# A change to a kernel

A Trainium2 kernel in Tile. Each change is traced through the code before it is run; then its result is given, and at the end why.

## The inputs

From the reference program:

~~~python
D_MODEL = 1024
BATCH = 1
SEQ = 256
DEPTH = 2
N_BRANCH = 4
BRANCH_W = D_MODEL // 4
POOL_WINDOWS = (2, 4, 8, 16)
POOL_GW = BRANCH_W // len(POOL_WINDOWS)
CONV_W = 3
DA_HEADS = 4
DA_HEAD_DIM = BRANCH_W // (2 * DA_HEADS)
DA_V_DIM = 2 * DA_HEAD_DIM
ROPE_THETA = 10000.0
Q_BLOCK = 128
SG_CHUNK = 128
SG_GROUPS = 4
SG_GW = BRANCH_W // SG_GROUPS
N_GROUPS = 4
EXPERTS_PER_GROUP = 4
N_EXPERTS = N_GROUPS * EXPERTS_PER_GROUP
TOP_K = 2
EXPERT_HIDDEN = 256
IN_COLS = BRANCH_W + 3 * BRANCH_W + 3 * BRANCH_W + 2 * BRANCH_W + N_BRANCH * D_MODEL
LN_EPS = 1e-5
NEG_INF = -1e30
DEEPNORM_ALPHA = (2 * DEPTH) ** 0.25
DEEPNORM_BETA = (8 * DEPTH) ** -0.25
kernel_name = 'hybrid_gated_pool_conv_diffattn_sgmlp_hmoe'
_drawn_inputs = setup_inputs
def setup_inputs(seed: int = 0) -> dict:
    key = jax.random.key(seed)
    ks = jax.random.split(key, 32)
    f32 = jnp.float32
    L = DEPTH
    def nrm(k, shape, scale):
        return jax.random.normal(k, shape, f32) * scale
    return {
        'x': nrm(ks[0], (BATCH, SEQ, D_MODEL), 1.0),
        'w_in': nrm(ks[1], (L, D_MODEL, IN_COLS), D_MODEL ** -0.5),
        'pool_w': nrm(ks[2], (L, len(POOL_WINDOWS), POOL_GW, POOL_GW), POOL_GW ** -0.5),
        'pool_scale': 1.0 + nrm(ks[3], (L, BRANCH_W), 0.02),
        'conv_w': nrm(ks[4], (L, CONV_W, BRANCH_W), CONV_W ** -0.5),
        'lam_q1': nrm(ks[5], (L, DA_HEAD_DIM), 0.1),
        'lam_k1': nrm(ks[6], (L, DA_HEAD_DIM), 0.1),
        'lam_q2': nrm(ks[7], (L, DA_HEAD_DIM), 0.1),
        'lam_k2': nrm(ks[8], (L, DA_HEAD_DIM), 0.1),
        'subln_g': 1.0 + nrm(ks[9], (L, DA_V_DIM), 0.02),
        'sg_ln_g': 1.0 + nrm(ks[10], (L, BRANCH_W), 0.02),
        'sg_ln_b': nrm(ks[11], (L, BRANCH_W), 0.02),
        'sg_w': nrm(ks[12], (L, SG_GROUPS, SG_CHUNK, SG_CHUNK), SG_CHUNK ** -0.5),
        'sg_b': 1.0 + nrm(ks[13], (L, SG_GROUPS, SG_CHUNK), 0.02),
        'w_branch': nrm(ks[14], (L, N_BRANCH, BRANCH_W, D_MODEL), BRANCH_W ** -0.5),
        'w_o': nrm(ks[15], (L, D_MODEL, D_MODEL), D_MODEL ** -0.5 * DEEPNORM_BETA),
        'ln1_g': 1.0 + nrm(ks[16], (L, D_MODEL), 0.02),
        'ln1_b': nrm(ks[17], (L, D_MODEL), 0.02),
        'w_rg': nrm(ks[18], (L, D_MODEL, N_GROUPS), D_MODEL ** -0.5),
        'b_rg': nrm(ks[19], (L, N_GROUPS), 0.01),
        'w_re': nrm(ks[20], (L, N_GROUPS, D_MODEL, EXPERTS_PER_GROUP), D_MODEL ** -0.5),
        'b_re': nrm(ks[21], (L, N_GROUPS, EXPERTS_PER_GROUP), 0.01),
        'w_gate': nrm(ks[22], (L, N_EXPERTS, D_MODEL, EXPERT_HIDDEN), D_MODEL ** -0.5),
        'w_up': nrm(ks[23], (L, N_EXPERTS, D_MODEL, EXPERT_HIDDEN), D_MODEL ** -0.5),
        'w_down': nrm(ks[24], (L, N_EXPERTS, EXPERT_HIDDEN, D_MODEL), EXPERT_HIDDEN ** -0.5 * DEEPNORM_BETA),
        'ln2_g': 1.0 + nrm(ks[25], (L, D_MODEL), 0.02),
        'ln2_b': nrm(ks[26], (L, D_MODEL), 0.02),
    }
def setup_inputs(seed=0):
    import zlib
    import numpy as np
    out = dict(_drawn_inputs(seed))
    spreads = {}
    factors = {'pool_scale': 8.0,
     'lam_q1': 3.562,
     'lam_k1': 3.184,
     'lam_q2': 3.397,
     'lam_k2': 6.155,
     'subln_g': 7.321,
     'sg_ln_g': 31.405,
     'sg_ln_b': 29.984,
     'sg_b': 21.436,
     'b_rg': 6.313,
     'b_re': 25.624}
    for name, (base, spread) in spreads.items():
        noise = np.random.default_rng([zlib.crc32(name.encode()), seed]).standard_normal(out[name].shape)
        drawn = base * np.exp(spread * noise) if base else spread * noise
        out[name] = __import__('jax').numpy.asarray(drawn.astype(out[name].dtype))
    for name, factor in factors.items():
        out[name] = (out[name] * factor).astype(out[name].dtype)
    return out
~~~

## The kernel

This version passes the check below. Parts that the changes do not touch are left out, as marked.

~~~python
import math
from contextlib import ExitStack
import numpy as np
import concourse.bass as bass
import concourse.tile as tile
from concourse import mybir
from concourse._compat import with_exitstack
F32 = mybir.dt.float32
F32R = mybir.dt.float32r
BF16 = mybir.dt.bfloat16
I32 = mybir.dt.int32
AF = mybir.ActivationFunctionType
OP = mybir.AluOpType
AX = mybir.AxisListType
L = 2
S = 256
D = 1024
P = 128
KD = D // P
ALPHA = (2 * L) ** 0.25
EPS = 1e-5
NU = 81
SCALE = 32 ** -0.5
RAW = 4
# ... lines 25 to 34 stand in the diff
B_N = 916
def unit_names():
    n = [("p", c) for c in ("u", "vv", "v", "q", "k", "pool", "gb", "gc", "h")]
    for half in range(2):
        for bi, br in enumerate((0, 1, 3, 2)):
            n += [("t", br, half, 0), ("t", br, half, 1)]
            if bi % 2 == 0:
                n.append(("b", br, {0: 1, 3: 2}[br], half))
    n += [("o", kh, half) for kh in range(2) for half in range(2)]
    n += [("g", e, kh) if kh < 2 else ("d", e) for e in range(NE) for kh in range(3)]
    return n
@with_exitstack
def trunk(ctx: ExitStack, tc: tile.TileContext, x, xT, wu, rows, brow, lnp, cst, ut, out):
    nc = tc.nc
    V, A, G, T = nc.vector, nc.scalar, nc.gpsimd, nc.tensor
    dp = ctx.enter_context(tc.tile_pool(name="dp", bufs=1, space=bass.MemoryType.DRAM))
    x2d = dp.tile([P, 2, D], F32, name="x2d")
    cp = ctx.enter_context(tc.tile_pool(name="cp", bufs=1))
    raw_p = ctx.enter_context(tc.tile_pool(name="raw", bufs=RAW))
    sp_p = ctx.enter_context(tc.tile_pool(name="sp", bufs=SPL))
# ... lines 55 to 62 stand in the diff
        uid[0] += 1
# ... lines 64 to 76 stand in the diff
        def __init__(self, l, i, pieces=1, raw=None):
            self.raw = raw if raw is not None else raw_p.tile([P, 2048], F32, tag="raw", name=nm("raw"))
            for q in range(pieces):
# ... lines 80 to 90 stand in the diff
            w = 1024 // k
            hi, lo = self.half(q)
            return [(hi[:, i * w:(i + 1) * w], lo[:, i * w:(i + 1) * w]) for i in range(k)]
    def load_xT():
        xr = raw_p.tile([P, 2048], F32, tag="raw", name=nm("xr"))
        thi = big.tile([P, KD, S], F32R, tag="thi", name=nm("thi"))
        tlo = big.tile([P, KD, S], F32R, tag="tlo", name=nm("tlo"))
        for q in range(2):
            nc.sync.dma_start(xr[:, q * 1024:(q + 1) * 1024], xT[:, q * 1024:(q + 1) * 1024])
            split(xr[:, q * 1024:(q + 1) * 1024].rearrange("p (k t) -> p k t", t=S),
                  thi[:, q * 4:q * 4 + 4, :], tlo[:, q * 4:q * 4 + 4, :])
        return thi, tlo
    first = load_xT()
# ... lines 104 to 107 left out
    cs = cp.tile([P, C_N], F32, name="cs")
    nc.sync.dma_start(cs, cst)
    utb = cp.tile([P, 2, P], BF16, name="utb")
    nc.sync.dma_start(utb, ut)
    oneb = cp.tile([P, P], BF16, name="oneb")
    G.memset(oneb, 1.0)
    onef = cp.tile([P, P], F32, name="onef")
# ... lines 115 to 121 stand in the diff
    rev = cs[:, C_REV:C_REV + 4]
    down15 = cs[:, C_15:C_15 + 16]
# ... lines 124 to 129 stand in the diff
        y = sm.tile([P, n], F32, tag=tag + "y", name=nm("y"))
        V.tensor_scalar(y.bitcast(I32), v.bitcast(I32), -0.5, 1597463007.0, op0=OP.mult, op1=OP.add)
        hv = sm.tile([P, n], F32, tag=tag + "hv", name=nm("hv"))
        V.tensor_scalar(hv, v, -0.5, None, op0=OP.mult)
        for _ in range(3):
            a = sm.tile([P, n], F32, tag=tag + "a", name=nm("a"))
# ... lines 136 to 140 left out
            y2 = sm.tile([P, n], F32, tag=tag + "y2", name=nm("y2"))
            V.scalar_tensor_tensor(y2, a, 1.5, y, op0=OP.add, op1=OP.mult)
            y = y2
        return y
    def three(ps, pairs, first=True, last=True):
        n = len(pairs) * 3
        i = 0
        for ah, al, bh, bl in pairs:
# ... lines 149 to 160 stand in the diff
            V.bn_stats(st[:, i, :], s_)
        mv = sm.tile([P, 2], F32, tag=tag + "mv", name=nm("mv"))
        V.bn_aggr(mv, st)
        return mv, rstd_of(mv[:, 1:2], 1, tag)
    def manual():
        return tc.manual_schedule(engines={mybir.EngineType.PE, mybir.EngineType.Activation, mybir.EngineType.DVE})
    HS = [slice(0, 512), slice(512, 1024)]
    def load_norm(l, i):
        r = []
        for j in range(2):
            r.append(mp.tile([P, D], F32, tag="gate", bufs=2, name=nm("lnp")))
            nc.sync.dma_start(r[j], lnp[l, i + j].partition_broadcast(P))
        return r
    def residual(x1, t, half, ps):
        V.scalar_tensor_tensor(x1[:, t, HS[half]], x1[:, t, HS[half]], ALPHA, ps, op0=OP.mult, op1=OP.add)
    def tr4(src, t, half):
        tp = psums()
        for k in range(4):
            T.transpose(tp[:, k * P:(k + 1) * P], src[:, t, (half * 4 + k) * P:(half * 4 + k + 1) * P], ident)
# ... lines 180 to 182 left out
    def row_to_parts(src, hi, lo, t, half):
        d = (slice(None), slice(half * 4, half * 4 + 4), slice(t * P, (t + 1) * P))
        split(tr4(src, t, half), hi[d], lo[d])
    class Norm:
        def __init__(self, st):
            t_ = lambda s_, w=1: sm.tile([P, w], F32, tag="ln" + s_, name=nm("n" + s_))
            self.mv = t_("mv", 2)
            V.bn_aggr(self.mv, st)
            self.v, self.y, self.hv, self.nmu, self.a = t_("v"), t_("y"), t_("hv"), t_("nmu"), t_("a")
            V.tensor_scalar(self.v, self.mv[:, 1:2], EPS, None, op0=OP.add)
            V.tensor_scalar(self.y.bitcast(I32), self.v.bitcast(I32), -0.5, 1597463007.0, op0=OP.mult, op1=OP.add)
            V.tensor_scalar(self.hv, self.v, -0.5, None, op0=OP.mult)
            V.tensor_scalar(self.nmu, self.mv[:, 0:1], -1.0, None, op0=OP.mult)
        def newton(self):
            V.scalar_tensor_tensor(self.a, self.y, self.hv[:, 0:1], self.y, op0=OP.mult, op1=OP.mult)
            V.scalar_tensor_tensor(self.y, self.a, 1.5, self.y, op0=OP.add, op1=OP.mult)
        def all(self):
            for _ in range(3):
# ... lines 201 to 208 stand in the diff
        def __init__(self, nrm, sw, lg, t):
            self.nrm, self.sw, self.lg, self.t = nrm, sw, lg, t
        def new(self, s_, shape, dt=F32):
            return sm.tile([P] + shape, dt, tag="r" + s_, name=nm("r" + s_))
        def first(self, s_, src, w):
            m = self.new("m" + s_, [w])
            V.tensor_reduce(m, src, axis=AX.X, op=OP.max)
            yield
            c = self.new("c" + s_, [w, 4])
            V.tensor_tensor(c, src, m[:, :, None].to_broadcast([P, w, 4]), op=OP.is_equal)
# ... lines 219 to 251 left out
        def gate(self):
# ... lines 253 to 266 left out
            dn = self.new("dn", [1])
# ... lines 268 to 271 left out
            V.reciprocal(dn, dn)
# ... lines 273 to 275 left out
            V.tensor_scalar(self.g16, g.rearrange("p a b -> p (a b)"), dn[:, 0:1], None, op0=OP.mult)
# ... lines 277 to 280 left out
            V.tensor_tensor(self.gh[:, :, 1], self.g16, f32(self.gh[:, :, 0]), op=OP.subtract)
            yield
    def step(gen, n=1):
        for _ in range(n):
            next(gen, None)
    def finish(*gens):
# ... lines 287 to 316 stand in the diff
        nc.sync.dma_start(x1, x_in)
        gb1 = load_norm(l, 0)
# ... lines 319 to 340 stand in the diff
                else:
                    r = None if i % AHEAD < RAW else sp_p.tile([P, 2048], F32, tag="sp", name=nm("wr"))
                    us.append(Unit(l, FIRST_E + 3 * feed[i][0] + feed[i][1], raw=r))
        def raw(e, j):
            look(at[e, j] + AHEAD)
# ... lines 346 to 355 stand in the diff
        def logits(lg, t, ks):
            for k in ks:
                T.matmul(lg, rT[:, k, tks[t]], wg[:, k, 0:20], start=(k == 0), stop=(k == KD - 1))
        Q = [mp.tile([P, NE, CAP], F32R, tag="qk", bufs=2, name=nm("Q")) for _ in range(2)]
        rts = [None, None]
        def rank(t):
            rk = psums()[:, :16]
            if t == 1:
                T.matmul(rk, oneb, rts[0].sel.rearrange("p g e -> p (g e)"), start=True, stop=False)
            T.matmul(rk, utb[:, 0, :], rts[t].sel.rearrange("p g e -> p (g e)"), start=(t == 0), stop=True)
            rts[t].slot(rk)
        def slots(t, e0, n):
# ... lines 368 to 393 stand in the diff
            out_part(0, 0, 1)
            out_part(0, 1, 0)
            res(0, 0, st[0])
            out_part(0, 1, 1)
            row_to_channels(x1, rT, 0, 0)
            res(0, 1, st[0])
# ... lines 400 to 406 stand in the diff
            r0 = rts[0] = Router(n0, sw, lg0, 0)
# ... lines 408 to 428 stand in the diff
            n1.all()
            r1 = rts[1] = Router(n1, sw, lg1, 1)
            c1 = r1.choose()
            n1.norm(x1[:, 1, HS[0]])
            step(c1, 3)
            n1.norm(x1[:, 1, HS[1]])
            step(c1, 3)
# ... lines 436 to 456 stand in the diff
                for j in range(2):
# ... lines 458 to 464 stand in the diff
                V.max(top, key)
                V.tensor_copy(topi, top)
                V.tensor_scalar(ei, topi, 15, None, op0=OP.bitwise_and)
                V.tensor_scalar(ei, ei, -3, 45 + l * NU + FIRST_E, op0=OP.mult, op1=OP.add)
            def spare(i, base, q, gt):
                oh = sm.tile([P, 16], F32, tag="oh", name=nm("oh"))
                V.tensor_scalar(oh, key, top[:, i:i + 1], None, op0=OP.is_equal)
                for t in range(2):
                    sg = sm.tile([P, 2], F32, tag="osg", name=nm("osg"))
                    for j, v in enumerate((rts[t].s16, rts[t].g16)):
                        m = sm.tile([P, 16], F32, tag="om", name=nm("om"))
                        V.tensor_tensor(m, v, oh, op=OP.mult)
                        V.tensor_reduce(sg[:, 0:1] if j == 0 else gt[:, t:t + 1], m, axis=AX.X, op=OP.add)
                    V.tensor_scalar(q[t].rearrange("p (j s) -> p j s", j=2),
                                    iota[:, None, base:base + CAP].to_broadcast([P, 2, CAP]), sg[:, 0:1], None, op0=OP.is_equal)
            def fetch(i, ww, wd):
                eu = nc.values_load(ei[0:1, i:i + 1], engines=(mybir.EngineType.SP,), min_val=l * NU + FIRST_E,
                                    max_val=l * NU + FIRST_E + 45)
                for j, w in enumerate((ww[:, 0:2048], ww[:, 2048:4096], wd)):
                    nc.sync.dma_start(w, wu[bass.ds(eu + j, 1)].rearrange("a p c -> p (a c)"))
            def gu(p, kh, ps):
                w = [raw(2 * p + j, kh) for j in range(2)]
                for k in range(4):
                    for j in range(2):
                        c = (p % 4) * P + j * CAP
                        T.matmul(ps[j * CAP:(j + 1) * CAP, :], xg[p // 4][:, 4 * kh + k, c:c + CAP],
                                 w[j][:, k * 512:(k + 1) * 512], start=(kh == 0 and k == 0), stop=(kh == 1 and k == 3))
            def down(p, aT, pd):
                w = [raw(2 * p + j, 2) for j in range(2)]
                for half in range(2):
                    for k in range(2):
                        for j in range(2):
# ... lines 497 to 553 stand in the diff
            fq = [oo[:, 768 + t * P:768 + (t + 1) * P] for t in range(2)]
            fg = oo[:, 1024:1026]
            spare(0, CAP, fq, fg)
            ww = mp.tile([P, 4096], F32, tag="T16b", name=nm("ow"))
            wd = big.tile([P, 2048], F32, tag="thi", name=nm("od"))
# ... lines 559 to 657 stand in the diff
                    T.matmul(ps[j * CAP:(j + 1) * CAP, 0:256].rearrange("p (g c) -> p g c", g=2), xs[:, k, :], wv[:, k, j],
# ... lines 659 to 668 stand in the diff
                             start=(k == 0), stop=(k == 1))
            yy = parts_of(pd)
# ... lines 671 to 681 stand in the diff
                chunk(i, base)
                if i == 0 and base + CAP < S:
                    past(base + CAP, 0)
                if i + 1 < 2 * S // (base + 1):
                    past(base, i + 1)
        past(CAP, 0)
    def layer(l, x_in, thi, tlo, last, early):
# ... lines 689 to 696 left out
        tks = [slice(0, P), slice(P, 2 * P)]
        merged = big.tile([P, 2, D], F32, tag="acc", name=nm("acc"))
        mhi = mlo = None
        if True:
            us = [unit() for _ in range(2)]
            rw = big.tile([P, W_N], F32, tag="rw", name=nm("rw"))
# ... lines 703 to 705 left out
            misc = big.tile([P, 2048], F32, tag="xtok", name=nm("misc"))
# ... lines 707 to 709 left out
            for t in range(2):
                for i in range(2):
                    ps = psum()[:, :256]
                    for q in range(2):
                        three(ps, [(thi[:, 4 * q + k, tks[t]], tlo[:, 4 * q + k, tks[t]], *w) for k, w in enumerate(us[i].views(q, 4))],
                              first=(q == 0), last=(q == 1))
# ... lines 716 to 718 left out
            for q in range(2):
                for t in range(2):
                    three(pv[t], [(thi[:, 4 * q + k, tks[t]], tlo[:, 4 * q + k, tks[t]], *w) for k, w in enumerate(u.views(q, 4))],
                          first=(q == 0), last=(q == 1))
# ... lines 723 to 744 left out
            yhl = mp.tile([P, 2, 4, 2, S], F32R, tag="T16b", name=nm("yhl"))
            yh = [yhl[:, 0, b_] for b_ in range(4)]
            yl = [yhl[:, 1, b_] for b_ in range(4)]
            scr = mp.tile([P, 2 * 1024 + 4 * 272 * 2], F32, tag="T16a", name=nm("scr"))
# ... lines 749 to 755 left out
            for name in ("q", "k"):
                res = proj_ch()
                src = mp.tile([P, 2, S], F32, tag="qk", bufs=2, name=nm("qk"))
# ... lines 759 to 781 left out
            for t in range(2):
                nk = (t + 1) * P
                po = psums()[:, :256]
                for hp in range(2):
# ... lines 786 to 810 left out
                    tp = psums().rearrange("p (h k) -> p h k", h=2)[:, :, :nk]
# ... lines 812 to 814 left out
                    aT = mp.tile([P, 2, 256], F32, tag="aT", bufs=2, name=nm("aT"))[:, :, :nk]
# ... lines 816 to 821 left out
                sq = mp.tile([P, 256], F32, tag="yc", bufs=2, name=nm("sq"))
# ... lines 823 to 826 left out
                yc = mp.tile([P, 256], F32, tag="yc", bufs=2, name=nm("yc"))
# ... lines 828 to 830 left out
                tp = psums()
                for j in range(2):
                    T.transpose(tp[:, j * P:(j + 1) * P], yc[:, j * P:(j + 1) * P], ident)
                split(tp[:, :256].rearrange("p (j q) -> p j q", j=2), yh[2][:, :, tks[t]], yl[2][:, :, tks[t]])
            PADW = 16
            W1 = S + PADW
            res = proj_ch()
            ap_ = ct()
            G.memset(ap_[:, :, :PADW], 0.0)
            for j in range(2):
                A.copy(ap_[:, j, PADW:], res[j])
            s2 = ct()
            G.memset(s2[:, :, 0:1], 0.0)
            V.tensor_tensor(s2[:, :, 1:], ap_[:, :, 1:], ap_[:, :, :W1 - 1], op=OP.add)
            s4 = ct()
            G.memset(s4[:, :, 0:2], 0.0)
            V.tensor_tensor(s4[:, :, 2:], s2[:, :, 2:], s2[:, :, :W1 - 2], op=OP.add)
            s8 = ct()
            V.tensor_tensor(s8[:, 1, 4:], s4[:, 1, 4:], s4[:, 1, :W1 - 4], op=OP.add)
# ... lines 850 to 859 stand in the diff
                T.matmul(pp[:, j, :], rw[:, W_PW + j * P:W_PW + (j + 1) * P], dd[:, j, :], start=True, stop=True)
            dq = s8[:, :, :S]
            for j in range(2):
                A.mul(dq[:, j, :], pp[:, j, :], rw[:, W_PS + j:W_PS + j + 1])
            split(dq, yh[0], yl[0])
            gbt = ct()[:, :, :S]
            gct = ct()[:, :, :S]
            res = proj_ch()
            for j in range(2):
                A.copy(gbt[:, j, :], res[j])
            res = proj_ch()
            for j in range(2):
                A.copy(gct[:, j, :], res[j])
            res = proj_ch()
            z = ct()
            G.memset(z[:, :, 0:2], 0.0)
            for j in range(2):
                V.tensor_tensor(z[:, j, 2:2 + S], res[j], gct[:, j, :], op=OP.mult)
# ... lines 878 to 887 left out
            for t in range(2):
                vv = uv[:, t, 256:]
                mv, rs = stats([vv], "sgl", 256)
                vn = mp.tile([P, 256], F32, tag="yc", bufs=2, name=nm("vn"))
                V.scalar_tensor_tensor(vn, vv, mv[:, 0:1], bc[:, B_SG:B_SG + 256], op0=OP.subtract, op1=OP.mult)
                V.scalar_tensor_tensor(vn, vn, rs[:, 0:1], bc[:, B_SBB:B_SBB + 256], op0=OP.mult, op1=OP.add)
                pg = psums()[:, :256]
                yd = mp.tile([P, 256], F32, tag="yc", bufs=2, name=nm("yd"))
# ... lines 896 to 902 left out
                tp = psums()
# ... lines 904 to 906 left out
            for half in range(2):
                wb = None
                for bi, br in enumerate((0, 1, 3, 2)):
                    g_ = mp.tile([P, 2, 512], F32, tag="gate", bufs=2, name=nm("gate"))
                    pg = [psum(), psum()]
                    for kh in range(2):
                        u = unit()
                        for q in range(2):
                            k0 = kh * 4 + q * 2
                            for t in range(2):
                                three(pg[t], [(thi[:, k0 + k, tks[t]], tlo[:, k0 + k, tks[t]], *w) for k, w in enumerate(u.views(q, 2))],
                                      first=(k0 == 0), last=(k0 == 6))
# ... lines 919 to 930 left out
                if half == 0:
                    mhl = mp.tile([P, 2, KD, S], F32R, tag="T16a", name=nm("mhl"))
                    mhi, mlo = mhl[:, 0], mhl[:, 1]
                for t in range(2):
                    tp = psums()
# ... lines 936 to 938 left out
                    split(tp.rearrange("p (k c) -> p k c", k=4), mhi[d], mlo[d])
            return tail(l, x_in, mhi, mlo, rw, wg, sw, unit, last)
    xt, (thi, tlo) = x, first
    for l in range(L):
        r = layer(l, xt, thi, tlo, l == L - 1, early)
        if r is not None:
            xt, thi, tlo, early = r
def constants():
    c = np.zeros((P, C_N), np.float32)
    half = 16
    inv = (np.float32(10000.0) ** (-np.arange(half, dtype=np.float32) / np.float32(half))).astype(np.float32)
    ang = (np.arange(S, dtype=np.float32)[:, None] * inv[None, :]).astype(np.float32)
    co = np.cos(ang.astype(np.float64)).astype(np.float32).T
    si = np.sin(ang.astype(np.float64)).astype(np.float32).T
    c[:, C_COS:C_COS + 256] = np.tile(co, (8, 1))
    c[:, C_SIN:C_SIN + 256] = np.tile(np.concatenate([-si, si], 0), (4, 1))
    i = np.arange(P)
    t = np.arange(S)
# ... lines 957 to 964 stand in the diff
        c[b * 32 + (r + 16) % 32, C_PERM + p] = 1.0
    c[:, C_ID:C_ID + 128] = np.eye(P)
    c[:, C_REV:C_REV + 4] = [4, 3, 2, 1]
    c[:, C_15:C_15 + 16] = 15 - np.arange(16)
    u = np.zeros((P, 2, P), np.float32)
    u[:, 0] = i[:, None] < i[None, :]
    u[:, 1] = np.where(i[:, None] >= i[None, :], 0.0, -1e30)
    import ml_dtypes
    u = u.astype(ml_dtypes.bfloat16)
    return c, u
COLS = {"pool": 0, "gb": 256, "gc": 512, "h": 768, "q": 1024, "k": 1280, "v": 1536, "u": 1792, "vv": 2048}
def kernel(**inputs):
    import concourse.bacc as bacc
    from concourse.bass_utils import run_bass_kernel_spmd
    I = {k: np.asarray(v) for k, v in inputs.items()}
    f = np.float32
# ... lines 981 to 1046 left out
~~~

## The check

Each version is built for the chip and then run in the instruction-level simulator with its race detector on. The run must end, and the outputs must be finite and agree with the reference within bounds. A version can fail by a data race, a semaphore race, a deadlock, NaN or inf, wrong values, a read of memory that it has not written, or a refusal by the build. The simulator fills memory that was never written with NaN and refuses most reads of bytes that still belong to an earlier tile. Tile gives a tile its slot at its first write; tiles of one tag take their slots in the order in which the code first writes them, while other ready work may be reordered; a deadlock over slots is found when the kernel is built.

## Change 1, to the kernel above

~~~diff
--- before.py
+++ after.py
@@ -25,10 +25,11 @@
 SPL = 8
 CAP = 64
 NE = 16
+NP = NE // 2
 AHEAD = RAW + SPL
 FIRST_E = 33
-C_COS, C_SIN, C_RC, C_IOTA, C_PERM, C_ID, C_REV, C_15 = 0, 256, 512, 1024, 1280, 1408, 1536, 1540
-C_N = 1556
+C_COS, C_SIN, C_RC, C_IOTA, C_PERM, C_ID, C_REV, C_15 = 0, 256, 512, 544, 800, 928, 1056, 1060
+C_N = 1076
 W_PS, W_CW, W_SB, W_R, W_WS, W_PW, W_G1, W_B1 = 0, 2, 8, 12, 172, 684, 940, 948
 W_N = 956
 B_SUB, B_SG, B_SBB, B_R, B_LAM = 0, 256, 512, 768, 788
@@ -55,8 +56,8 @@
     mp = ctx.enter_context(tc.tile_pool(name="mp", bufs=1))
     big = ctx.enter_context(tc.tile_pool(name="big", bufs=1))
     sm = ctx.enter_context(tc.tile_pool(name="sm", bufs=2))
-    ps_mm = ctx.enter_context(tc.tile_pool(name="ps_mm", bufs=3, space=bass.MemoryType.PSUM))
-    ps_dn = ctx.enter_context(tc.tile_pool(name="ps_dn", bufs=3, space=bass.MemoryType.PSUM))
+    ps_mm = ctx.enter_context(tc.tile_pool(name="ps_mm", bufs=4, space=bass.MemoryType.PSUM))
+    ps_dn = ctx.enter_context(tc.tile_pool(name="ps_dn", bufs=2, space=bass.MemoryType.PSUM))
     ps_sm = ctx.enter_context(tc.tile_pool(name="ps_sm", bufs=2, space=bass.MemoryType.PSUM))
     uid = [0]
     def nm(s):
@@ -64,13 +65,15 @@
         return f"{s}{uid[0]}"
     def f32(ap):
         return ap.bitcast(F32)
-    def split(src, hi, lo):
+    def split(src, hi, lo, eng=V):
         A.copy(hi, src)
-        V.tensor_tensor(lo, src, f32(hi), op=OP.subtract)
+        eng.tensor_tensor(lo, src, f32(hi), op=OP.subtract)
     def psum():
         return ps_mm.tile([P, 512], F32, tag="mm", name=nm("mm"))
+    def psumd():
+        return ps_dn.tile([P, 512], F32, tag="dn", name=nm("dn"))
     def psum2():
-        return [ps_dn.tile([P, 512], F32, tag="dn", name=nm("dn")) for _ in range(2)]
+        return [psumd(), psumd()]
     def psums():
         return ps_sm.tile([P, 512], F32, tag="sm", name=nm("ps"))
     class Unit:
@@ -80,11 +83,11 @@
                 c = slice(q * 2048 // pieces, (q + 1) * 2048 // pieces)
                 nc.sync.dma_start(self.raw[:, c], wu[l * NU + i][:, c])
             self.parts = {}
-        def half(self, q):
+        def half(self, q, eng=V):
             if q not in self.parts:
                 hl = sp_p.tile([P, 2, 1024], F32R, tag="sp", name=nm("sp"))
                 hi, lo = hl[:, 0], hl[:, 1]
-                split(self.raw[:, q * 1024:(q + 1) * 1024], hi, lo)
+                split(self.raw[:, q * 1024:(q + 1) * 1024], hi, lo, eng)
                 self.parts[q] = (hi, lo)
             return self.parts[q]
         def views(self, q, k):
@@ -115,7 +118,7 @@
     G.memset(onef, 1.0)
     cos = cs[:, C_COS:C_COS + 256]
     sin = cs[:, C_SIN:C_SIN + 256]
-    rc = cs[:, C_RC:C_RC + 512].rearrange("p (j t) -> p j t", j=2)
+    rc = cs[:, C_RC:C_RC + 32].rearrange("p (j t) -> p j t", j=2)
     iota = cs[:, C_IOTA:C_IOTA + 256]
     perm = cs[:, C_PERM:C_PERM + 128]
     ident = cs[:, C_ID:C_ID + 128]
@@ -124,6 +127,8 @@
     identb = cp.tile([P, P], BF16, name="identb")
     G.tensor_copy(identb, ident)
     maskb = utb[:, 1, :]
+    idr = cp.tile([P, P], F32R, name="idr")
+    G.tensor_copy(idr, ident)
     def rstd_of(var, n, tag):
         v = sm.tile([P, n], F32, tag=tag + "v", name=nm("v"))
         V.tensor_scalar(v, var, EPS, None, op0=OP.add)
@@ -149,12 +154,6 @@
             for a, b in ((ah, bh), (al, bh), (ah, bl)):
                 T.matmul(ps, a, b, start=(first and i == 0), stop=(last and i == n - 1))
                 i += 1
-    def halves(src, dst_of, t, after):
-        for q in range(2):
-            tp = psums()
-            for k in range(4):
-                T.transpose(tp[:, k * P:(k + 1) * P], src[:, t, (q * 4 + k) * P:(q * 4 + k + 1) * P], ident)
-            after(q, tp.rearrange("p (k c) -> p k c", k=4))
     def stats(src, tag, w):
         st = sm.tile([P, len(src), 6], F32, tag=tag + "st", name=nm("st"))
         for i, s_ in enumerate(src):
@@ -201,8 +200,8 @@
                 self.newton()
         def norm(self, xs):
             V.tensor_scalar(xs, xs, self.mv[:, 0:1], self.y[:, 0:1], op0=OP.subtract, op1=OP.mult)
-        def scale(self, xs, g):
-            return V.scalar_tensor_tensor(xs, xs, self.mv[:, 0:1], g, op0=OP.subtract, op1=OP.mult)
+        def scale(self, xs, g, src):
+            return V.scalar_tensor_tensor(xs, src, self.mv[:, 0:1], g, op0=OP.subtract, op1=OP.mult)
         def shift(self, xs, b):
             return V.scalar_tensor_tensor(xs, xs, self.y[:, 0:1], b, op0=OP.mult, op1=OP.add)
     class Router:
@@ -287,30 +286,21 @@
         left = list(gens)
         while left:
             left = [g for g in left if next(g, left) is not left]
-    def expert_act(ps, gate, si=None):
-        if si is None:
-            si = mp.tile([P, 256], F32, tag="yc", bufs=2, name=nm("si"))
+    def expert_act(ps, gate):
+        si = mp.tile([P, 256], F32, tag="yc", bufs=2, name=nm("si"))
         A.activation(si, ps[:, 0:256], AF.Silu)
         V.scalar_tensor_tensor(si, ps[:, 256:512], gate, si, op0=OP.mult, op1=OP.mult)
         return si
-    def expert_act_T(si, aT=None, tp=None):
-        tp = (psums() if tp is None else tp)[:, :256]
+    def expert_act_T(si, tp):
         for j in range(2):
             T.transpose(tp[:, j * P:(j + 1) * P], si[:, j * P:(j + 1) * P], ident)
-        if aT is None:
-            aT = mp.tile([P, 2, P], F32, tag="aT", bufs=2, name=nm("aT"))
+        aT = mp.tile([P, 2, P], F32, tag="aT", bufs=2, name=nm("aT"))
         A.copy(aT, tp.rearrange("p (j q) -> p j q", j=2))
         return aT
-    def parts_of(ps, yy=None):
-        if yy is None:
-            yy = mp.tile([P, 2, 512], F32R, tag="gate", bufs=2, name=nm("yy"))
+    def parts_of(ps):
+        yy = mp.tile([P, 2, 512], F32R, tag="gate", bufs=2, name=nm("yy"))
         split(ps, yy[:, 0], yy[:, 1])
         return yy
-    def scatter_mm(q, yy, ps=None, first=True, last=True):
-        ps = psum() if ps is None else ps
-        for i in range(2):
-            T.matmul(ps, q, yy[:, i], start=(first and i == 0), stop=(last and i == 1))
-        return ps
     def tail(l, x_in, mhi, mlo, rw, wg, sw, unit, last):
         tks = [slice(0, P), slice(P, 2 * P)]
         x1 = big.tile([P, 2, D], F32, tag="xtok", name=nm("x1"))
@@ -319,22 +309,20 @@
         rT = big.tile([P, KD, S], F32, tag="acc", name=nm("rT"))
         xh = big.tile([P, 2, D], F32R, tag="thi", name=nm("xh"))
         xl = big.tile([P, 2, D], F32R, tag="tlo", name=nm("xl"))
-        acc = [[None, None], [None, None]]
-        acc[0] = psum2()
-        acc[1] = [psum(), psum()]
+        po = [[psum(), psum()] for _ in range(2)]
         wo = {}
         for kh in range(2):
             for half in range(2):
                 u = unit()
                 wo[kh, half] = u.views(0, 2) + u.views(1, 2)
-        feed = [(e, j) for p in range(NE // 2 + 1) for e, j in
-                ([(2 * p + i, j) for j in range(2) for i in range(2)] if p < NE // 2 else [])
+        feed = [(e, j) for p in range(NP + 1) for e, j in
+                ([(2 * p + i, j) for j in range(2) for i in range(2)] if p < NP else [])
                 + ([(2 * p - 2 + i, 2) for i in range(2)] if p else [])]
         at = {f_: i for i, f_ in enumerate(feed)}
         us = []
-        limit = [len(feed) + (0 if last else 2)]
+        limit = len(feed) + (0 if last else 2)
         def look(n):
-            while len(us) < min(n, limit[0]):
+            while len(us) < min(n, limit):
                 i = len(us)
                 if i >= len(feed):
                     us.append(Unit(l + 1, i - len(feed)))
@@ -346,10 +334,10 @@
             return us[at[e, j]].raw
         look(AHEAD)
         def out_part(t, kh, half):
-            three(acc[t][half], [(mhi[:, 4 * kh + k, tks[t]], mlo[:, 4 * kh + k, tks[t]], *wo[kh, half][k]) for k in range(4)],
+            three(po[t][half], [(mhi[:, 4 * kh + k, tks[t]], mlo[:, 4 * kh + k, tks[t]], *wo[kh, half][k]) for k in range(4)],
                   first=(kh == 0), last=(kh == 1))
         def res(t, half, st):
-            residual(x1, t, half, acc[t][half])
+            residual(x1, t, half, po[t][half])
             V.bn_stats(st[:, half, :], x1[:, t, HS[half]])
         def parts(t, half):
             split(x1[:, t, HS[half]], xh[:, t, HS[half]], xl[:, t, HS[half]])
@@ -368,26 +356,21 @@
             V.tensor_tensor(Q[t][:, e0:e0 + n, :], iota[:, None, :CAP].to_broadcast([P, n, CAP]),
                             rts[t].s16[:, e0:e0 + n, None].to_broadcast([P, n, CAP]), op=OP.is_equal)
         xg = [None, None]
-        def gather(c, i):
-            if c % 2 == 0 and i == 0:
-                xg[c // 2] = mp.tile([P, KD, 512], F32, tag="T16b" if c == 0 else "T16a", name=nm("xg"))
-            pg = psum()
-            for j in range(2):
-                k = 2 * i + j
-                n = 0
-                for t in range(2):
-                    for xx in (xh, xl):
-                        T.matmul(pg[:, j * 256:(j + 1) * 256], xx[:, t, k * P:(k + 1) * P],
-                                 Q[t][:, 4 * c:4 * c + 4, :].rearrange("p e s -> p (e s)"), start=(n == 0), stop=(n == 3))
-                        n += 1
-            for j in range(2):
-                k = 2 * i + j
-                dst, src = xg[c // 2][:, k, (c % 2) * 256:(c % 2 + 1) * 256], pg[:, j * 256:(j + 1) * 256]
-                g_, b_ = rw[:, W_G1 + k:W_G1 + k + 1], rw[:, W_B1 + k:W_B1 + k + 1]
-                if j == 0:
-                    A.activation(dst, src, AF.Identity, bias=b_, scale=g_)
-                else:
-                    V.tensor_scalar(dst, src, g_, b_, op0=OP.mult, op1=OP.add)
+        pgs = {}
+        def gather(c, k, t):
+            if xg[c] is None:
+                xg[c] = mp.tile([P, KD, 512], F32, tag="T16b" if c == 0 else "T16a", name=nm("xg"))
+            if t == 0:
+                pgs[k] = psum() if c == 0 else psumd()
+            for i, xx in enumerate((xh, xl)):
+                T.matmul(pgs[k], xx[:, t, k * P:(k + 1) * P], Q[t][:, 8 * c:8 * c + 8, :].rearrange("p e s -> p (e s)"),
+                         start=(t == 0 and i == 0), stop=(t == 1 and i == 1))
+        def gathered(c, k):
+            g_, b_ = rw[:, W_G1 + k:W_G1 + k + 1], rw[:, W_B1 + k:W_B1 + k + 1]
+            if k % 2 == 0:
+                A.activation(xg[c][:, k, :], pgs[k], AF.Identity, bias=b_, scale=g_)
+            else:
+                V.tensor_scalar(xg[c][:, k, :], pgs[k], g_, b_, op0=OP.mult, op1=OP.add)
         with manual():
             st = [sm.tile([P, 2, 6], F32, tag=f"lnst{t}", name=nm("st")) for t in range(2)]
             out_part(0, 0, 0)
@@ -400,7 +383,7 @@
             n0 = Norm(st[0])
             out_part(1, 0, 0)
             row_to_channels(x1, rT, 0, 1)
-            lg0 = ps_dn.tile([P, 512], F32, tag="dn", name=nm("lg"))[:, :20]
+            lg0 = psumd()[:, :20]
             n0.all()
             n0.norm(x1[:, 0, HS[0]])
             logits(lg0, 0, range(KD))
@@ -408,21 +391,23 @@
             c0 = r0.choose()
             step(c0, 2)
             n0.norm(x1[:, 0, HS[1]])
-            out_part(1, 0, 1)
+            out_part(1, 1, 0)
             step(c0, 4)
             parts(0, 0)
             step(c0, 5)
             parts(0, 1)
             finish(c0)
-            out_part(1, 1, 0)
+            out_part(1, 0, 1)
             rank(0)
             res(1, 0, st[1])
             slots(0, 0, NE)
             row_to_channels(x1, rT, 1, 0)
             out_part(1, 1, 1)
-            lg1 = ps_dn.tile([P, 512], F32, tag="dn", name=nm("lg"))[:, :20]
+            lg1 = psumd()[:, :20]
             logits(lg1, 1, range(4))
             res(1, 1, st[1])
+            gather(0, 0, 0)
+            gather(0, 1, 0)
             row_to_channels(x1, rT, 1, 1)
             logits(lg1, 1, range(4, 8))
             n1 = Norm(st[1])
@@ -436,21 +421,28 @@
             parts(1, 0)
             step(c1, 4)
             parts(1, 1)
+            gather(0, 2, 0)
+            gather(0, 3, 0)
             finish(c1)
             rank(1)
-            slots(1, 0, 4)
-            for i in range(4):
-                gather(0, i)
-            slots(1, 4, NE - 4)
+            slots(1, 0, 8)
+            for k in range(4):
+                gather(0, k, 1)
+                gathered(0, k)
+            for k in range(4, 8):
+                gather(0, k, 0)
+                gather(0, k, 1)
+                gathered(0, k)
+            slots(1, 8, 8)
             finish(r0.gate(), r1.gate())
-            gs = sm.tile([P, NE // 2], F32, tag="gs", name=nm("gs"))
+            gs = sm.tile([P, NP], F32, tag="gs", name=nm("gs"))
             key = sm.tile([P, 16], F32, tag="key", name=nm("key"))
             top = sm.tile([P, 8], F32, tag="top", name=nm("top"))
             topi = sm.tile([P, 8], I32, tag="topi", name=nm("topi"))
             ei = sm.tile([P, 8], I32, tag="ei", name=nm("ei"))
             def slot_gates():
-                gp = psums()[:, :NE * 2].rearrange("p (a b) -> p a b", b=4)
-                for p_ in range(NE // 2):
+                gp = psumd()[:, :NE * 2].rearrange("p (a b) -> p a b", b=4)
+                for p_ in range(NP):
                     for t in range(2):
                         T.matmul(gp[:, p_, :], Q[t][:, 2 * p_:2 * p_ + 2, :].rearrange("p e s -> p (e s)"),
                                  rts[t].gh[:, 2 * p_:2 * p_ + 2, :].rearrange("p a b -> p (a b)"), start=(t == 0), stop=(t == 1))
@@ -458,7 +450,7 @@
                     r = slice(j * CAP, (j + 1) * CAP)
                     V.tensor_reduce(gs[r, :], gp[r, :, 2 * j:2 * j + 2], axis=AX.X, op=OP.add)
             def counts():
-                cn = psums()[:, :16]
+                cn = psumd()[:, :16]
                 for t in range(2):
                     T.matmul(cn, oneb, rts[t].sel.rearrange("p g e -> p (g e)"), start=(t == 0), stop=(t == 1))
                 V.scalar_tensor_tensor(key, cn, 16.0, down15, op0=OP.mult, op1=OP.add)
@@ -497,57 +489,69 @@
                             c = slice(j * CAP, (j + 1) * CAP)
                             T.matmul(pd[half][c, :], aT[:, k, c], w[j][:, k * 1024 + half * 512:k * 1024 + (half + 1) * 512],
                                      start=(k == 0), stop=(k == 1))
-            def slots_T(p):
-                tp = psums()[:, :S]
+            def slots_T(p, tp):
                 for t in range(2):
                     T.transpose(tp[:, tks[t]], f32(Q[t][:, 2 * p:2 * p + 2, :].rearrange("p e s -> p (e s)")), ident)
                 qt = mp.tile([P, S], F32R, tag="QT", bufs=2, name=nm("QT"))
-                A.copy(qt, tp)
+                A.copy(qt, tp[:, :S])
                 return qt
-            def scatter(p, qt, ys, t):
+            def scatter(p, qt, yy, halves=(0, 1)):
+                for half in halves:
+                    for t in range(2):
+                        for i in range(2):
+                            T.matmul(acc[t][half], qt[:, tks[t]], yy[half][:, i], start=(p == 0 and i == 0), stop=(p == NP - 1 and i == 1))
+            def residual_parts(t):
+                hl = big.tile([P, 2, D], F32R, tag="acc", name=nm("hl"))
+                A.mul(hl[:, 0], x1[:, t, :], ALPHA)
+                V.scalar_tensor_tensor(hl[:, 1], x1[:, t, :], ALPHA, f32(hl[:, 0]), op0=OP.mult, op1=OP.subtract)
+                return hl
+            def residual_mm(t, hl):
                 for half in range(2):
-                    mt = moe[:, t, HS[half]]
-                    ps = scatter_mm(qt[:, tks[t]], ys[half])
-                    if p == 0:
-                        V.scalar_tensor_tensor(mt, x1[:, t, HS[half]], ALPHA, ps, op0=OP.mult, op1=OP.add)
-                    else:
-                        V.tensor_tensor(mt, mt, ps, op=OP.add)
-            moe = big.tile([P, 2, D], F32, tag="acc", name=nm("moe"))
-            todo = None
-            def first_part(p, ps, si):
-                if p < NE // 2:
-                    ps = psum()
-                    gu(p, 0, ps)
-                aT = expert_act_T(si) if p else None
-                if todo:
-                    scatter(*todo, 0)
-                if p < NE // 2:
-                    gu(p, 1, ps)
-                    if p == 0:
-                        slot_gates()
-                    si = expert_act(ps, gs[:, p:p + 1])
-                if todo:
-                    scatter(*todo, 1)
-                return aT, si
-            def second_part(p, aT, yy=None):
-                qt = slots_T(p)
-                pd = psum2()
+                    for i in range(2):
+                        T.matmul(acc[t][half], idr, hl[:, i, HS[half]], start=False, stop=False)
+            def start(p):
+                ps = psums()
+                gu(p, 0, ps)
+                return ps
+            def turn(p, si):
+                tp = psums()
+                qt = slots_T(p, tp)
+                return qt, expert_act_T(si, tp[:, S:])
+            def end(p, ps):
+                gu(p, 1, ps)
+                return expert_act(ps, gs[:, p:p + 1])
+            def out_(p, qt, aT):
+                pd = [psumd(), psumd()]
                 down(p, aT, pd)
-                return p, qt, [parts_of(pd[half], None if yy is None else yy[:, half]) for half in range(2)]
-            aT, si = first_part(0, None, None)
+                return p, qt, [parts_of(pd[half]) for half in range(2)]
+            ps = start(0)
+            gu(0, 1, ps)
+            slot_gates()
+            si = expert_act(ps, gs[:, 0:1])
             counts()
             for t in range(2):
                 for half in range(2):
                     xs = x1[:, t, HS[half]]
                     V.tensor_tensor(xs, xs, gb1[0][:, HS[half]], op=OP.mult)
                     V.tensor_tensor(xs, xs, gb1[1][:, HS[half]], op=OP.add)
-            more = {0: [(1, 0), (1, 1), (1, 2), (1, 3)], 1: [(2, 0), (2, 1)], 2: [(2, 2), (2, 3)],
-                    3: [(3, 0), (3, 1), (3, 2), (3, 3)]}
-            for p in range(4):
-                aT, si = first_part(p + 1, None, si)
-                for g in more[p]:
-                    gather(*g)
-                todo = second_part(p, aT)
+            acc = None
+            todo = None
+            more = {0: (0, 1, 2), 1: (3, 4, 5), 2: (6, 7)}
+            def pair(p, si, todo, ps=None):
+                ps = ps or start(p + 1)
+                qt, aT = turn(p, si)
+                if todo:
+                    scatter(*todo)
+                si = end(p + 1, ps)
+                for k in more.get(p, ()):
+                    for t in range(2):
+                        gather(1, k, t)
+                    gathered(1, k)
+                return si, out_(p, qt, aT)
+            si, todo = pair(0, si, None)
+            acc = [[psum(), psum()] for _ in range(2)]
+            for p in range(1, 4):
+                si, todo = pair(p, si, todo)
                 if p == 1:
                     most = nc.values_load(topi[0:1, 0:1], min_val=0, max_val=16 * S + 15)
             oo = big.tile([P, 1040], F32, tag="tlo", name=nm("oo"))
@@ -559,99 +563,85 @@
         with tc.If(most > 16 * CAP + 15):
             fetch(0, ww, wd)
         with manual():
-            aT, si = first_part(5, None, si)
-            todo = second_part(4, aT)
-            aT, si = first_part(6, None, si)
-        overflow(topi, most, spare, fetch, ww, wd, oo, fq, fg, x1, moe)
+            hl = residual_parts(0)
+            si, todo = pair(4, si, todo)
+            residual_mm(0, hl)
+            hl = residual_parts(1)
+            si, todo = pair(5, si, todo)
+            residual_mm(1, hl)
+            ps = start(7)
+        overflow(topi, most, spare, fetch, ww, wd, oo, fq, fg, x1, acc)
         with manual():
-            for p in (5, 6):
-                if p == 6:
-                    aT, si = first_part(7, None, si)
-                if p == 6 and not last:
-                    look(limit[0])
-                    for q in range(2):
-                        us[len(feed)].half(q)
-                todo = second_part(p, aT)
+            si, todo = pair(6, si, todo, ps)
+            look(limit)
             gb2 = mp.tile([P, 2, D], F32, tag="T16a", name=nm("lnp"))
             nc.sync.dma_start(gb2, lnp[l, 2:4].partition_broadcast(P))
-            aT = expert_act_T(si)
-            fin = {}
-            qt = slots_T(7)
+            tp = psums()
+            qt = slots_T(7, tp)
+            aT = expert_act_T(si, tp[:, S:])
+            scatter(*todo)
+            pd = [psumd(), psumd()]
+            down(7, aT, pd)
             for half in range(2):
-                fin[0, half] = scatter_mm(todo[1][:, tks[0]], todo[2][half], last=False)
-            pd = psum2()
-            down(7, aT, pd)
-            if not last:
-                for q in range(2):
-                    us[len(feed) + 1].half(q)
-            yy = mp.tile([P, 2, 2, 512], F32R, tag="T16b", name=nm("yy"))
-            ys = [parts_of(pd[half], yy[:, half]) for half in range(2)]
-            for half in range(2):
-                fin[1, half] = scatter_mm(todo[1][:, tks[1]], todo[2][half], psum() if half == 0 else psums(), last=False)
-            for t in range(2):
-                for half in range(2):
-                    scatter_mm(qt[:, tks[t]], ys[half], fin[t, half], first=False)
+                scatter(7, qt, {half: parts_of(pd[half])}, (half,))
+            y = big.tile([P, 2, D], F32, tag="acc", name=nm("y"))
             if not last:
                 nhi = big.tile([P, KD, S], F32R, tag="thi", name=nm("nhi"))
                 nlo = big.tile([P, KD, S], F32R, tag="tlo", name=nm("nlo"))
+                for i in range(2):
+                    for q in range(2):
+                        us[len(feed) + i].half(q, G)
             st = [sm.tile([P, 2, 6], F32, tag=f"lnst{t}", name=nm("st")) for t in range(2)]
-            def add(t, half):
-                mt = moe[:, t, HS[half]]
-                V.tensor_tensor(mt, mt, fin[t, half], op=OP.add)
-                V.bn_stats(st[t][:, half, :], mt)
             def done(t, half):
                 if last:
-                    nc.sync.dma_start(out[t * P:(t + 1) * P, HS[half]], moe[:, t, HS[half]])
+                    nc.sync.dma_start(out[t * P:(t + 1) * P, HS[half]], y[:, t, HS[half]])
                 else:
-                    row_to_parts(moe, nhi, nlo, t, half)
+                    row_to_parts(y, nhi, nlo, t, half)
             def norm2(t):
                 n_ = Norm(st[t])
                 n_.newton()
-                n_.scale(moe[:, t, HS[0]], gb2[:, 0, HS[0]])
-                n_.newton()
-                n_.scale(moe[:, t, HS[1]], gb2[:, 0, HS[1]])
-                n_.newton()
                 for half in range(2):
-                    n_.shift(moe[:, t, HS[half]], gb2[:, 1, HS[half]])
-            add(0, 0)
-            add(0, 1)
+                    n_.scale(y[:, t, HS[half]], gb2[:, 0, HS[half]], acc[t][half])
+                    n_.newton()
+                for half in range(2):
+                    n_.shift(y[:, t, HS[half]], gb2[:, 1, HS[half]])
+            for half in range(2):
+                V.bn_stats(st[0][:, half, :], acc[0][half])
             norm2(0)
             for half in range(2):
-                add(1, half)
+                V.bn_stats(st[1][:, half, :], acc[1][half])
                 done(0, half)
             norm2(1)
             for half in range(2):
                 done(1, half)
             if not last:
-                nc.sync.dma_start(x2d, moe)
+                nc.sync.dma_start(x2d, y)
         return None if last else (x2d, nhi, nlo, us[len(feed):])
-    def overflow(topi, k0, spare, fetch, ww, wd, oo, q, gt, x1, moe):
+    def overflow(topi, k0, spare, fetch, ww, wd, oo, q, gt, x1, acc):
         tks = [slice(0, P), slice(P, 2 * P)]
         xs = oo[:, 0:512].rearrange("p (k s) -> p k s", k=KD)
         si = oo[:, 512:640]
         aT = oo[:, 640:768]
-        def bank():
-            return ps_dn.tile([P, 512], F32, tag="dn", name=nm("od"))
         def chunk(i, base):
             if i or base > CAP:
                 fetch(i, ww, wd)
                 spare(i, base, q, gt)
-            pg = bank()
+            pg = psumd()
             for k in range(KD):
                 for t in range(2):
                     T.matmul(pg[:, k * CAP:(k + 1) * CAP], x1[:, t, k * P:(k + 1) * P], q[t][:, :CAP], start=(t == 0), stop=(t == 1))
             A.copy(xs, pg.rearrange("p (k s) -> p k s", k=KD))
-            gp = bank()[:, :1]
+            gp = psumd()[:, :1]
             for t in range(2):
                 T.matmul(gp, q[t], gt[:, t:t + 1], start=(t == 0), stop=(t == 1))
             g_ = sm.tile([P, 1], F32, tag="og", name=nm("og"))
             V.tensor_copy(g_, gp)
-            tp = bank()[:, :S]
+            tp = psumd()[:, :S]
             for t in range(2):
                 T.transpose(tp[:, tks[t]], q[t], ident)
             qt = mp.tile([P, S], F32R, tag="QT", bufs=2, name=nm("QT"))
             V.tensor_copy(qt, tp)
-            ps = bank()
+            ps = psumd()
             wv = ww.rearrange("p (k g j c) -> p k j g c", k=KD, g=2, j=2)
             for k in range(KD):
                 for j in range(2):
@@ -659,10 +649,10 @@
                              start=(k == 0), stop=(k == KD - 1))
             A.activation(si, ps[:, 0:P], AF.Silu)
             V.scalar_tensor_tensor(si, ps[:, P:2 * P], g_[:, 0:1], si, op0=OP.mult, op1=OP.mult)
-            tp = bank()[:, :P]
+            tp = psumd()[:, :P]
             T.transpose(tp, si, ident)
             A.copy(aT, tp)
-            pd = bank()
+            pd = psumd()
             for k in range(2):
                 for j in range(2):
                     T.matmul(pd[j * CAP:(j + 1) * CAP, :], aT[:, k * CAP:(k + 1) * CAP], wd[:, k * 1024 + j * 512:k * 1024 + (j + 1) * 512],
@@ -671,11 +661,8 @@
             for t in range(2):
                 for half in range(2):
                     r = slice(half * CAP, (half + 1) * CAP)
-                    mt = moe[:, t, HS[half]]
-                    ps = bank()
                     for i_ in range(2):
-                        T.matmul(ps, qt[r, tks[t]], yy[r, i_], start=(i_ == 0), stop=(i_ == 1))
-                    V.tensor_tensor(mt, mt, ps, op=OP.add)
+                        T.matmul(acc[t][half], qt[r, tks[t]], yy[r, i_], start=False, stop=False)
         def past(base, i):
             k_ = nc.values_load(topi[0:1, i:i + 1], min_val=0, max_val=16 * S + 15) if i or base > CAP else k0
             with tc.If(k_ > 16 * base + 15):
@@ -850,10 +837,9 @@
             s16 = s2
             V.tensor_tensor(s16[64:128, 1, 12:], s8[64:128, 1, 12:], s8[64:128, 1, 4:W1 - 8], op=OP.add)
             dd = s4[:, :, PADW:]
-            V.tensor_tensor(dd[64:128, 0, :], s4[64:128, 0, PADW:], rc[64:128, 0, :], op=OP.mult)
-            V.tensor_tensor(dd[0:64, 0, :], s2[0:64, 0, PADW:], rc[0:64, 0, :], op=OP.mult)
-            V.tensor_tensor(dd[0:64, 1, :], s8[0:64, 1, PADW:], rc[0:64, 1, :], op=OP.mult)
-            V.tensor_tensor(dd[64:128, 1, :], s16[64:128, 1, PADW:], rc[64:128, 1, :], op=OP.mult)
+            for j, r, sums in ((0, slice(64, 128), s4), (0, slice(0, 64), s2), (1, slice(0, 64), s8), (1, slice(64, 128), s16)):
+                V.tensor_tensor(dd[r, j, :16], sums[r, j, PADW:PADW + 16], rc[r, j, :], op=OP.mult)
+                V.tensor_scalar(dd[r, j, 16:], sums[r, j, PADW + 16:], rc[r, j, 15:16], None, op0=OP.mult)
             V.tensor_tensor(dd, dd, ap_[:, :, PADW:], op=OP.subtract)
             pp = psums().rearrange("p (j t) -> p j t", j=2)
             for j in range(2):
@@ -957,8 +943,8 @@
     for j in range(2):
         for q in range(2):
             w = (2, 4, 8, 16)[2 * j + q]
-            c[q * 64:(q + 1) * 64, C_RC + 256 * j:C_RC + 256 * (j + 1)] = (
-                np.float32(1.0) / np.minimum(t + 1, w).astype(np.float32))
+            c[q * 64:(q + 1) * 64, C_RC + 16 * j:C_RC + 16 * (j + 1)] = (
+                np.float32(1.0) / np.minimum(t[:16] + 1, w).astype(np.float32))
     c[:, C_IOTA:C_IOTA + 256] = np.arange(1, 257)
     for p in range(P):
         b, r = divmod(p, 32)
~~~

### Trace

1. Hunks in order.
- Constants: `NP = 8`; `rc` shrinks from 512 to 32 columns, `C_N` 1076.
- PSUM pools: "mm" 3 to 4 banks, "dn" 3 to 2, "sm" 2.
- `split` and `Unit.half` take an engine; `psumd` added.
- `idr`: new F32R tile written by `G.tensor_copy`.
- `halves`, `scatter_mm`, `bank` removed; `scale` takes `src`.
- `po`: four "mm" tiles.
- `gather(c, k, t)` fills a whole bank for 8 experts; `pgs` is "mm" for c = 0, "dn" for c = 1.
- `out_part(1,1,0)` and `out_part(1,0,1)` swapped; early gathers inserted.
- `gp`, `cn` move to "dn".
- Expert loop: `acc` is four persistent "mm" tiles; residual enters by matmul from `hl` (tag "acc"); `ps`, `tp` on "sm".
- Final norm reads PSUM and writes `y`; GpSimd splits the next layer's units.
- `overflow` adds into `acc` with `start=False`.
- Pooling scale split at column 16; `constants` follows.

2. Constants and banks. 512+32 = 544, +256 = 800, +128 = 928, +128 = 1056, +4 = 1060, +16 = 1076: consistent. For t ≥ 15, min(t+1, w) = w with w ≤ 16, so `rc[r, j, 15:16]` is the right scalar for columns 16 onward, on the same partitions `r`. Banks: 4+2+2 = 8.

3. "mm" slots, call them a to d. `po[0][0]` a, `po[0][1]` b, `po[1][0]` c (`out_part(1,0,0)`), `po[1][1]` d (`out_part(1,0,1)`). Each group has kh = 0 before kh = 1 after the swap. `gather(0,0,0)` and `gather(0,1,0)` take a and b, freed by `res(0,·)`. `gather(0,2,0)`, `gather(0,3,0)` follow `res(1,0)` and `res(1,1)`. All four are held until `gathered(0,k)`; `rank` uses "sm", logits "dn", so nothing in between asks for "mm". k = 4 follows `gathered(0,0)`. Reads: `xh[:, 0]` from `parts(0,·)`, `Q[0]` from `slots(0,0,NE)`, `Q[1][:, 0:8]` from `slots(1,0,8)`, all earlier in the code.

4. Do `lg0`, `lg1` starve two "dn" banks? The next "dn" tile is `gp`, after `finish(r0.gate(), r1.gate())`, so the router's reads precede it. Then `cn`, then gathers k = 0,1,2, each followed by `gathered`, then `pd` twice, each freed by `parts_of`. Every reader precedes the allocation two later.

5. "sm" with two slots. `ps0`; `pair(0)`: `ps1`, with `ps0` read by `expert_act`; `tp0` takes `ps0`'s slot; `ps2` takes `tp0`'s slot, freed in `turn`; `tp1` takes `ps1`'s, freed in `end`. `start(7)` holds one bank across `overflow`, which uses "dn" only. `tp` holds the slot transposes in columns 0:256 and the activation transposes in 256:512; transposes overwrite, and Tile orders the scalar copy against TensorE in one bank.

6. Tag "gate", two slots. `gb1` is last read in the gain loop before `pair(0)`. In `pair(p)`, `scatter(*todo)` reads pair p−1's two `yy` before `out_` allocates two more. In the tail `scatter(*todo)` for p = 6 precedes `parts_of` for 7. "QT": `qt_p` and `qt_{p-1}` coexist, two slots suffice.

7. `xg` coverage. `gu(p)` reads `xg[p // 4]`; `start(4)` runs in `pair(3)`; `more` finishes k = 7 in `pair(2)`. Column `(p % 4)*128 + j*64` is expert 2(p%4)+j of the eight. `oo` on "tlo" and `wd` on "thi" come after the last gather of `xl`, `xh`.

8. Accumulation in `acc`. First write: `scatter(0)` in `pair(1)`, `start=(p == 0 and i == 0)`, one whole bank per (t, half), 128 partitions. The closure reads `acc` after its reassignment. The Trainium skill, PSUM — Partial Sum Buffer, states that a matmul without the first flag adds where the bit is set; no other group shares these banks. Order: scatter 0,1,2; 3 in `pair(4)`; residual 0; 4; residual 1; overflow; 5 in `pair(6)`; 6; 7 with `stop`. All eight pairs and both residuals are present. No `psum()` call occurs while `acc` lives.

9. `hl`. hi = F32R(αx), lo = αx − hi, summed through the identity; `x1` holds the gained and shifted value by then. Tag "acc", one slot: `rT` (last read by logits), `hl0`, `hl1` after `residual_mm(0)`, `y` after `residual_mm(1)`. `idr` is written once at setup, SBUF to SBUF. Whether the builder accepts an F32R output on GpSimd is not stated by the Trainium skill; no printed rule forbids it. The same holds for `half(q, G)`, whose operands `raw`, `hi`, `lo` are all SBUF.

10. Overflow matmuls. `qt[r]` with r = 0:64 or 64:128 are different row tiles. The Trainium skill, PSUM — Partial Sum Buffer, warns that different row tiles must not write one bank together. Half 0 always goes to `acc[t][0]`, half 1 to `acc[t][1]`: distinct tiles, distinct banks. Between these 64-row matmuls and the 128-row ones on the same bank the rows overlap. The block's `psumd()` chain (`pg`, `gp`, `tp`, `ps`, `tp`, `pd`) has each tile read before the allocation two later, and the two `pd` of pair 5 were freed by `parts_of` before entry. Inside, `parts_of(pd)` takes a "gate" slot.

11. That "gate" slot needs the same test as step 6. At `overflow`, `todo` holds pair 5: `si, todo = pair(5, si, todo)` ends in `out_`, which allocates two `yy` tiles, `tag="gate", bufs=2`. Both slots are taken. Their readers are `scatter(*todo)` inside `pair(6, si, todo, ps)`, after the `If`. The chunk's `yy = parts_of(pd)` asks for a third. In the earlier version `first_part(6)` scattered pair 4's `yy` before `overflow`, and `second_part(5)` came after it, so both slots were free. That release is gone. The `If` body is scheduled as one unit, and `pair(6)` cannot move ahead: its scatter writes `acc`, which the block's matmuls write earlier in program order. Cycle: the block's `yy` waits for pair 5's `yy` to be released, which waits for `scatter(5)`, which follows the block's writes to `acc`, which read the block's `yy`. Slots are assigned at build, whether or not the branch is taken.

12. "QT" at the same point: `qt4` was read by `scatter(4)` in `pair(5)`, so one slot is free for the chunk; later chunks reuse it while `qt5` stays live. "yc": `si6` is live, the block uses `oo`.

13. Final norm. `bn_stats` and `scale` each take one PSUM tensor input; `newton` runs three times. `look(limit)` fetches units 48 and 49 on "raw" after their predecessors' readers in code order. `gb2` on "T16a" follows `gu(7,1)`.

14. Ranking. The slot cycle of step 11 follows from printed lines on every schedule and is met at build. The GpSimd F32R writes of step 9 could be refused earlier, but nothing shown says so. The forecast is a deadlock over "gate" slots in `overflow`.

Verdict before the run: it deadlocks (chance of passing: 6 in 100).

### Result

The version deadlocked.

~~~text
DeadlockException: Deadlock detected!
Tile misc726_4256 (needed by I-4585, InstActivation from kernel.py::768) is waiting for a slot of tag 'xtok' of pool 'big' (bufs=1); all of that tag's slots are held by x1257_1767.
Tile lnp690_4115 (needed by I-4116, InstDMACopy from kernel.py::578) is waiting for a slot of tag 'T16a' of pool 'mp' (bufs=1); all of that tag's slots are held by xg391_2298.
Tile raw750_4504 (needed by I-4505, InstDMACopy from kernel.py::84) is waiting for a slot of tag 'raw' of pool 'raw' (bufs=4); all of that tag's slots are held by raw489_2725, raw493_2740, raw731_4361, raw742_4433.
Tile QT501_2797 (needed by I-2770, BassTileConditionalBlock from kernel.py::668) is waiting for a slot of tag 'QT' of pool 'mp' (bufs=2); only 1 of that tag's slots is held (by QT486_2709), but this control-flow block can't start until as many are free as its body uses.
If the tiles on a line above must be live at the same time, raise bufs= for their tag or give some of them another tag.
  line 1029, in kernel: with tile.TileContext(nc, schedule_with_timeline_sim=True) as tc:
~~~

## Trying a fix

Step 11 named the missing release: pair 5 stays unscattered across `overflow`. The message shows it on QT: QT486 holds one of two slots, while block I-2770 needs both, since its nested chunks allocate several; step 12's one free slot is insufficient. A repair must run scatter 5 before `overflow`.

~~~diff
--- before.py
+++ after.py
@@ -571,7 +571,8 @@
             residual_mm(1, hl)
             ps = start(7)
+            scatter(*todo)
         overflow(topi, most, spare, fetch, ww, wd, oo, fq, fg, x1, acc)
         with manual():
-            si, todo = pair(6, si, todo, ps)
+            si, todo = pair(6, si, None, ps)
             look(limit)
             gb2 = mp.tile([P, 2, D], F32, tag="T16a", name=nm("lnp"))
~~~

Scatter 5 is the last reader of `qt` and both `yy` of pair 5, so both QT and both gate slots are free at the block; both dn banks are free after `parts_of`. Each pair is still added once, and `pair(6)` skips its scatter through `None`. The waits on xtok, T16a and raw lie behind the block. The main remaining risk is a hidden fault in matmuls into `acc` inside the block, or in GpSimd's F32R writes. Chance of passing: 77 in 100.

The patched version passed the check.

The run confirms the repair in build and simulator; the patched version was not run on a chip. The patch cures the fault for the check: pair 5's tiles are released before the block, and each pair is still added once. It gives up scatter 5 as work placed between `turn(6, si)` and `end(7, ps)` in `pair(6)`. Whether the overflow branch ran is not shown. The try's "A repair must run scatter 5 before `overflow`" is too strict: the message also offers a larger `bufs=` or another tag; neither was run.

## Why change 1 failed

The deciding rule comes from the message: a control-flow block cannot start until as many slots of a tag are free as its body uses, not counting slots that tiles it uses, like `acc` here, already hold. A tile that is read only after the block can therefore hold it back although one slot is free.

In the earlier kernel `first_part(6, None, si)` scattered pair 4 before `overflow`, and `second_part(5, aT)` came after it, so no pair's "QT" or "gate" tiles were live across the block. Pair 5's `aT` and pair 6's `si` were, but the block's body takes no tile of their tags.

On a chip. The build stops while the instructions are being ordered, so no program exists and nothing reaches a chip.

The trace in hindsight. Step 11 found the right lines, but through "gate", a tag that the message does not name; the patched version frees those slots too. Step 12 is false: "one slot is free for the chunk; later chunks reuse it while `qt5` stays live". The block waits for both "QT" slots. Step 14's forecast of a deadlock held, but the tag reported is "QT". Step 13 is false on `look(limit)`: units 48 and 49 are already fetched in `pair(5)`, by `raw(13, 1)` (`look(49)`) and `raw(10, 2)` (`look(50)`), the first ahead of the matmuls that read unit 36, so `look(limit)` adds nothing. Step 4 rested on left-out router lines. Step 9's doubt is settled for the build and simulator: the patched version keeps `G.tensor_copy(idr, ident)` and `half(q, G)`. It also keeps the `start=False` matmuls into `acc` of steps 8 and 10.

To carry over. When a change leaves tiles live across a `tc.If` block, check every tag that the block's body allocates: the block starts only once as many slots are free as its body uses, not counting slots that tiles it uses already hold, so a tile whose last reader follows the block can hold it back even with one slot free.
